# A change to a kernel

A Trainium2 kernel in Tile. Each change is traced through the code before it is run; then its result is given, and at the end why.

## The inputs

From the reference program:

~~~python
D_MODEL = 1024
BATCH = 1
SEQ = 512
DEPTH = 1
D_RNN = 1280
RNN_BLOCKS = 10
RNN_BW = D_RNN // RNN_BLOCKS
CONV_W = 4
LRU_C = 8.0
N_HEADS = 8
HEAD_DIM = 128
D_ATT = N_HEADS * HEAD_DIM
KV_RANK = 256
IDX_HEADS = 8
IDX_DIM = 64
TOPK_MAX = 256
Q_BLOCK = 128
IDX_SCALE = IDX_DIM ** -0.5 * IDX_HEADS ** -0.5
ATT_SCALE = HEAD_DIM ** -0.5
N_GROUPS = 4
EXP_PER_GROUP = 8
N_EXPERTS = N_GROUPS * EXP_PER_GROUP
TOP_K_INNER = 2
D_EXPERT = 512
MOE_BLOCK = 128
N_BRANCH = 2
EPS = 1e-6
SPLITS = (D_RNN, D_RNN, D_ATT, KV_RANK, IDX_HEADS * IDX_DIM, IDX_DIM, IDX_HEADS, N_BRANCH * D_MODEL)
D_IN = sum(SPLITS)
DEPTH_2 = 2
GRID_W = 64
NA_HEADS = 8
NA_HEAD_DIM = 64
NA_WIDTH = NA_HEADS * NA_HEAD_DIM
NA_WIN_ROWS = 8
NA_WIN_COLS = 16
NA_COL_BLOCK = NA_WIN_COLS
NA_KEY_COL_BLOCK = 2 * NA_WIN_COLS
DIFF_HEADS = 4
DIFF_HEAD_DIM = 64
DIFF_QK_WIDTH = DIFF_HEADS * 2 * DIFF_HEAD_DIM
DIFF_V_WIDTH = DIFF_HEADS * 2 * DIFF_HEAD_DIM
MLA_HEADS = 8
MLA_NOPE_DIM = 64
MLA_V_DIM = 64
def setup_inputs(seed=0):
    out = dict(first_inputs(seed))
    for name, value in second_inputs(seed + 1).items():
        if name != "x":
            out[name + "_2"] = value
    return out
def setup_inputs(seed=0):
    import zlib
    import numpy as np
    out = dict(_drawn_inputs(seed))
    spreads = {}
    factors = {'b_mod': 3.206,
     'norm1_g': 5.235,
     'conv_b': 6.79,
     'b_rg_a': 8.0,
     'b_rg_x': 8.0,
     'kv_norm_g': 8.0,
     'norm2_g': 7.306,
     'b_group': 7.373,
     'b_expert': 8.0,
     'final_g': 5.48,
     'b_gate_2': 8.0,
     'na_rpb_2': 8.0,
     'diff_lambda_2': 6.224,
     'diff_subln_g_2': 8.0,
     'mla_q_norm_g_2': 8.0,
     'mla_kv_norm_g_2': 8.0,
     'w_mla_qb_2': 5.013,
     'w_mla_kvb_2': 2.988}
    for name, (base, spread) in spreads.items():
        noise = np.random.default_rng([zlib.crc32(name.encode()), seed]).standard_normal(out[name].shape)
        drawn = base * np.exp(spread * noise) if base else spread * noise
        out[name] = __import__('jax').numpy.asarray(drawn.astype(out[name].dtype))
    for name, factor in factors.items():
        out[name] = (out[name] * factor).astype(out[name].dtype)
    return out
~~~

## The kernel

This version passes the check below. Parts that the changes do not touch are left out, as marked.

~~~python
import math
from contextlib import ExitStack
import numpy as np
import concourse.bass as bass
import concourse.tile as tile
from concourse import mybir
from concourse.bass import ds
F32 = mybir.dt.float32
F32R = mybir.dt.float32r
BF16 = mybir.dt.bfloat16
I32 = mybir.dt.int32
AF = mybir.ActivationFunctionType
OP = mybir.AluOpType
AX = mybir.AxisListType.X
PSUM = bass.MemoryType.PSUM
DRAM = bass.MemoryType.DRAM
T = 512
D = 1024
NEG = -1e30
ALPHA = 4.0 ** 0.25
D_FF = 2816
SHIFT = 20.0
# ... lines 23 to 34 left out
    for i in range(4):
        for q in range(128):
            pos[i, q] = (q % 8) * 64 + 16 * i + q // 8
    for name, rot in (("rope8", 16), ("rope16", 32)):
        half = rot // 2
        inv = np.exp(np.float32(-math.log(500000.0)) * np.arange(half, dtype=np.float32) / np.float32(half)).astype(np.float32)
        ang = (pos[:, :, None] * inv[None, None, :]).astype(np.float32)
        cs = np.stack([np.cos(ang), np.sin(ang)], 0).astype(np.float32)
        c[name] = np.ascontiguousarray(cs.transpose(2, 0, 1, 3))
    m = np.zeros((128, 4, 32), np.float32)
    for n in range(4):
        ks = min(max(16 * n - 8, 0), 32)
        for q in range(128):
            qc = 16 * n + q // 8
            ws = min(max(qc - 8, 0), 48)
            kc = ks + np.arange(32)
            m[q, n] = np.where((kc >= ws) & (kc < ws + 16), 0.0, NEG)
    c["colmask"] = m
    return c
def build(ctx, tc, I, out, dbg=None):
    nc = tc.nc
    V, S, G, PE = nc.vector, nc.scalar, nc.gpsimd, nc.tensor
    cp = ctx.enter_context(tc.tile_pool(name="cp", bufs=1))
    sb = ctx.enter_context(tc.tile_pool(name="sb", bufs=1))
    pp = ctx.enter_context(tc.tile_pool(name="pp", bufs=1, space=PSUM))
    dr = ctx.enter_context(tc.tile_pool(name="dr", bufs=1, space=DRAM))
    load = nc.sync.dma_start
    NB = dict(PG=24, PT=6, SG=5, SA=9, RAW=3, WH=3, WL=3, SM=24)
    uid = [0]
    def t_(shape, dt, tag, name):
        uid[0] += 1
        return sb.tile(shape, dt, tag=tag, bufs=NB[tag], name=f"{name}_{uid[0]}")
    def pg(name, dt=F32R, shape=(128, 2, 512)):
        return t_(list(shape), dt, "PG", name)
    def pt_(name, dt=F32R, shape=(128, 2, 512)):
        return t_(list(shape), dt, "PT", name)
    def weave(*streams):
        live = [[g, n, 0] for g, n in streams]
        while live:
            s = min(live, key=lambda e: e[2] / e[1])
            s[2] += 1
            try:
                next(s[0])
            except StopIteration:
                live.remove(s)
    def pipelined(n, score, out, steps=4):
        late = None
        for h in range(n + 1):
            for i in range(steps):
                if h < n:
                    score(h, i)
                if h:
                    products = out(h - 1, i)
                    rest = late and late()
                    late = products
# ... lines 90 to 94 left out
    def sg(name, w=512, dt=F32):
        return t_([128, w], dt, "SG", name)
    def sa(name, w=512, dt=F32):
        return t_([128, w], dt, "SA", name)
    def sm(name, w, dt=F32):
        return t_([128, w], dt, "SM", name)
    def mmp(name, tag="mm"):
        uid[0] += 1
        return pp.tile([128, 512], F32, tag=tag, bufs=dict(mm=4, tr=3, po=1)[tag], name=f"{name}_{uid[0]}")
    def trp(name):
        return mmp(name, "tr")
    def const(name, shape, dt=F32):
        return cp.tile(list(shape), dt, name=name)
    def f(ap):
        return ap.bitcast(F32)
    def split(hi, lo, src, eng=None):
        S.copy(hi, src)
        (eng or V).tensor_tensor(lo, src, f(hi), OP.subtract)
    def split_sb(hi, lo, src):
        V.tensor_copy(hi, src)
        V.tensor_tensor(lo, src, f(hi), OP.subtract)
    ident = const("ident", [128, 128])
    load(ident, I["k_ident"])
# ... lines 118 to 130 left out
    def columns(specs, tag):
        rows = t_([128, 128], F32, "SG", f"rows{tag}")
        n = 0
        for name, ap, k in specs:
            src = ap.rearrange("(k p) -> k p", p=128) if len(ap.shape) == 1 else \
                ap.rearrange("a (k p) -> (a k) p", p=128)
            nc.scalar.dma_start(rows[n:n + k, :], src)
            n += k
        ps = trp(f"rowst{tag}")
        PE.transpose(ps[:, 0:n], rows[0:n, :], ident[0:n, 0:n])
        cols = const(f"cols{tag}", [128, n])
        V.tensor_copy(cols, ps[:, 0:n])
        n = 0
        for name, ap, k in specs:
            col[name] = cols[:, n:n + k]
            n += k
    columns(R0, "0")
    def rsqrt(v, n):
        y = sm("rsy", n)
        S.activation(y, v, AF.Abs_reciprocal_sqrt)
        t = sm("rst", n)
        V.tensor_tensor(t, y, y, OP.mult)
        V.scalar_tensor_tensor(t, t, -0.5, v, OP.mult, OP.mult)
        V.scalar_tensor_tensor(t, t, 1.5, y, OP.add, OP.mult)
        return t
    def exp_small(out, x, n):
# ... lines 157 to 169 left out
        V.tensor_tensor(out, p, ki.bitcast(F32), OP.mult)
    def bn_part(src, st=None, j=0, k=1):
        if st is None:
            st = sm("bst", 6 * k)
        V.bn_stats(st[:, 6 * j:6 * j + 6], src)
        return st
    def bn_done(st):
        mv = sm("bmv", 2)
        V.bn_aggr(mv, st.rearrange("p (a b) -> p a b", b=6))
        return mv
    def bn(src, n):
        k = -(-n // 512)
        st = None
        for j in range(k):
            st = bn_part(src[:, j * 512:min(n, j * 512 + 512)], st, j, k)
        return bn_done(st)
    def rms_stat(src, n, eps):
        return rms_of(bn(src, n), eps)
    def rms_of(mv, eps):
        v = sm("msq", 1)
        V.scalar_tensor_tensor(v, mv[:, 0:1], mv[:, 0:1], mv[:, 1:2], OP.mult, OP.add)
        V.tensor_scalar(v, v, eps, None, OP.add)
        return rsqrt(v, 1)
    def ln_stat(mv, v):
        r = rsqrt(v, 1)
        nm = sm("bnm", 1)
        V.scalar_tensor_tensor(nm, mv[:, 0:1], -1.0, r, OP.mult, OP.mult)
        return r, nm
    def transposed(tiles, name, evac):
        w = tiles[0].shape[1]
        for k in range(w // 128):
            b = trp(f"{name}{k}")
            for i in range(4):
                PE.transpose(b[:, i * 128:(i + 1) * 128], tiles[i][:, k * 128:(k + 1) * 128], ident)
            evac(k, b)
    def affine_pages(tiles, gcol, bcol, name):
        pages = []
        def ev(k, b):
            s = sg("aff")
            if bcol is None:
                S.activation(s, b, AF.Copy, scale=gcol[:, k:k + 1])
            else:
                S.activation(s, b, AF.Identity, bias=bcol[:, k:k + 1], scale=gcol[:, k:k + 1])
            p = pg(name)
            split_sb(p[:, 0], p[:, 1], s)
            pages.append(p)
        transposed(tiles, name, ev)
        return pages
    def groups(kt, g):
        n = -(-kt // g)
        base, r = divmod(kt, n)
        o, k = [], 0
        for i in range(n):
            w = base + (1 if i < r else 0)
            o.append((k, w))
            k += w
        return o
    def mm3(ps, l, r, start, stop):
        mmk(ps, [(l, r)], start, stop)
    def mmk(ps, pairs, start, stop):
        for n, (l, r) in enumerate(pairs):
            PE.matmul(ps, l[0], r[1], start=start and n == 0, stop=False)
            PE.matmul(ps, l[1], r[0], start=False, stop=False)
        for n, (l, r) in enumerate(pairs):
            PE.matmul(ps, l[0], r[0], start=False, stop=stop and n == len(pairs) - 1)
    def stacked_k(src, name, view=lambda t: t):
        p = pg(name)
        for m in range(2):
            own, other = slice(64 * m, 64 * m + 64), slice(64 - 64 * m, 128 - 64 * m)
            S.copy(view(p[own, m]), src[own])
            V.tensor_tensor(view(p[other, m]), src[own], f(view(p[own, m])), OP.subtract)
        return p
    def stacked_q(src, name, lo=None):
        p = pg(name)
        lo = sa(name, 512, F32R) if lo is None else lo
        for m in range(2):
            own, other = slice(64 * m, 64 * m + 64), slice(64 - 64 * m, 128 - 64 * m)
            S.copy(p[own, m], src[own])
            V.tensor_tensor(lo[own], src[own], f(p[own, m]), OP.subtract)
            G.tensor_copy(p[other, m], f(p[own, m]))
        return p, lo
    def mm_stacked(ps, q, k, m, cols):
        own = slice(64 * m, 64 * m + 64)
        PE.matmul(ps, q[1][own, cols], k[own], start=True, stop=False)
        PE.matmul(ps, q[0][:, m, cols], k, start=False, stop=True)
    class FM:
        def __init__(self, W, xs, base, end, eng=None):
            self.eng = eng
            self.W, self.xs, self.base, self.end = W, xs, base, end
            self.kgs = groups(len(xs), 8)
            self.cur = -1
        def fetch(self, c0):
            gi = (c0 - self.base) // 256
            if gi != self.cur:
                self.cur = gi
                g0 = self.base + gi * 256
                self.g0 = g0
                gw = min(256, self.end - g0)
                self.raws = []
                for k0, g in self.kgs:
                    r = t_([128, g, gw], F32, "RAW", "raw")
                    load(r, self.W[k0 * 128:(k0 + g) * 128, g0:g0 + gw].rearrange("(k p) n -> p k n", p=128))
                    self.raws.append(r)
            return c0 - self.g0
        def early(self, cols, name="fm"):
            o = []
            for fm, c0 in cols:
                o0 = fm.fetch(c0)
                hi = t_([128, 8, 128], F32R, "WH", "wh")
                lo = t_([128, 8, 128], F32R, "WL", "wl")
                split(hi, lo, fm.raws[0][:, :, o0:o0 + 128], fm.eng)
                o.append((mmp(name), hi, lo))
            for tk in (slice(0, 256), slice(256, 512)):
                for ps, hi, lo in o:
                    mmk(ps[:, tk], [((hi[:, k], lo[:, k]), (x[:, 0, tk], x[:, 1, tk])) for k, x in enumerate(self.xs)], True, True)
            return [ps for ps, _, _ in o]
        def tile(self, c0, w=128, name="fm"):
            o = self.fetch(c0)
            ps = mmp(name)
            kt = len(self.xs)
            for (k0, g), raw in zip(self.kgs, self.raws):
                hi = t_([128, g, w], F32R, "WH", "wh")
                lo = t_([128, g, w], F32R, "WL", "wl")
                split(hi, lo, raw[:, :, o:o + w], self.eng)
                xs = self.xs[k0:k0 + g]
                mmk(ps[0:w, :], [((hi[:, k], lo[:, k]), (x[:, 0], x[:, 1])) for k, x in enumerate(xs)],
                    k0 == 0, k0 + g == kt)
            return ps
    class TM:
        def __init__(self, kt, W, c0, n, name="tm", lead=0, tail=0):
            self.kt, self.W, self.c0, self.n, self.name, self.lead, self.tail = kt, W, c0, n, name, lead, tail
            gr = 2048 // n
            raws = [(k, min(gr, kt - k)) for k in range(0, kt, gr)] if n == 512 else groups(kt, gr)
            self.pieces = [(k0, k1, g1) for k0, g in raws for k1, g1 in groups(g, 1024 // n)]
            self.size = dict(raws)
            self.raw = {}
            for p in self.pieces[:lead]:
                self.fetch(p[0])
            self.first = None
        def fetch(self, k0):
            n, g = self.n, self.size[k0]
            if k0 not in self.raw:
                self.raw[k0] = t_([128, g, n], F32, "RAW", "raw")
                load(self.raw[k0], self.W[k0 * 128:(k0 + g) * 128, self.c0:self.c0 + n].rearrange("(k p) n -> p k n", p=128))
            return self.raw[k0]
        def piece(self, p, page=None):
            k0, k1, g1 = p
            raw = self.fetch(k0)
            if page is not None:
                hi, lo = page("wh"), page("wl")
            else:
                hi = t_([128, g1, self.n], F32R, "WH", "wh")
                lo = t_([128, g1, self.n], F32R, "WL", "wl")
            split(hi, lo, raw[:, k1:k1 + g1, :])
            return k0 + k1, g1, hi, lo
        def prepare(self):
            if self.first is None:
                self.first = [self.piece(p) for p in self.pieces[:self.lead]]
            return self
        def run(self, xs, evac, nxt=None):
            n, kt = self.n, self.kt
            pss = [None] * 4
            def products(i, k, g, hi, lo):
                if pss[i] is None:
                    pss[i] = mmp(f"{self.name}{i}")
                tk = slice(i * 128, (i + 1) * 128)
                mmk(pss[i][:, 0:n], [((xs[k + m][:, 0, tk], xs[k + m][:, 1, tk]), (hi[:, m], lo[:, m])) for m in range(g)],
                    k == 0, k + g == kt)
# ... lines 338 to 357 left out
    def dense_tm_g(xs, W, c0, n, evac, name="tm", **k):
        yield from TM(len(xs), W, c0, n, name, **k).run(xs, evac)
    def lagging(gen, later, lag=1):
        for _ in gen:
            while len(later) > lag:
                later.pop(0)()
        while later:
            later.pop(0)()
    def dense_tm(*a, **k):
        for _ in dense_tm_g(*a, **k):
            pass
# ... lines 369 to 380 left out
    for i in range(4):
        sq = t_([128, 1024], F32, "WH", "sq")
        ms = sm("ms", 1)
        S.activation(sq, xt[i], AF.Square, accum_out=ms)
# ... lines 385 to 389 left out
    uT = []
    qps = [mmp("qi") for _ in range(4)]
    PLAN = [(1, 1, 1, 1), (0, 0, 0, 0), (1, 1, 0, 0), (1, 1, 1, 1)]
    def mod_weights(j):
        raws = []
        k0 = 0
        while k0 < 8:
            big = PLAN[j][k0 // 2]
            g = 4 if big else 2
            raw = t_([128, g, 2, 256], F32, "RAW" if big else "PT", "raw")
            for t in range(2):
                load(raw[:, :, t], w_mod[k0 * 128:(k0 + g) * 128, t * 1024 + j * 256:t * 1024 + (j + 1) * 256]
# ... lines 402 to 405 left out
    def index_weights(j):
        raw = pg("qiw", F32)
        load(raw, w_in[j * 256:(j + 1) * 256, 3840:4352].rearrange("(k p) n -> p k n", p=128))
        return raw
    def modulation(j, raws):
        acc = sa("macc")
        a2 = acc.rearrange("p (t n) -> p t n", t=2)
        for k in range(8):
            src = raws[k]
            if k == 0:
                V.tensor_scalar(a2, src, csil[:, 0:1], None, OP.mult)
            else:
                V.scalar_tensor_tensor(a2, src, csil[:, k:k + 1], a2, OP.mult, OP.add)
        return acc
    def modulated_input(j, acc):
        ps = trp("modc")
        for m in range(4):
            PE.matmul(ps[:, m:m + 1], acc[:, m * 128:(m + 1) * 128], ones[:, 0:1], start=True, stop=True)
        c2 = slice(2 * j, 2 * j + 2)
        V.tensor_tensor(modc[:, c2], ps[:, 0:2], col["b_mod"][:, c2], OP.add)
        c8 = slice(8 + 2 * j, 10 + 2 * j)
        V.tensor_tensor(modc[:, c8], ps[:, 2:4], col["b_mod"][:, c8], OP.add)
        V.scalar_tensor_tensor(A1[:, c2], modc[:, c8], 1.0, col["norm1_g"][:, c2], OP.add, OP.mult)
        for k in range(2 * j, 2 * j + 2):
            b = trp("ut")
            for i in range(4):
                PE.transpose(b[:, i * 128:(i + 1) * 128], xt[i][:, k * 128:(k + 1) * 128], ident)
            s = sg("us")
            S.activation(s, b, AF.Identity, bias=modc[:, k:k + 1], scale=A1[:, k:k + 1])
            p = pg("uT")
            split(p[:, 0], p[:, 1], s)
            uT.append(p)
    def index_queries(j, raw):
        hi = t_([128, 2, 512], F32R, "WH", "wh")
        lo = t_([128, 2, 512], F32R, "WL", "wl")
        split(hi, lo, raw, G)
        for m in range(4):
            cs = slice(m * 128, m * 128 + 128)
            mmk(qps[m], [((hi[:, t, cs], lo[:, t, cs]), (uT[2 * j + t][:, 0], uT[2 * j + t][:, 1])) for t in range(2)],
                j == 0, j == 3)
    wm = [mod_weights(0), mod_weights(1)]
    wq, acc = [], []
    for j in range(6):
        if j < 4:
            wq.append(index_weights(j))
            acc.append(modulation(j, wm[j]))
        if j < 2:
            wm.append(mod_weights(j + 2))
        if 0 < j < 5:
            modulated_input(j - 1, acc[j - 1])
        if j > 1:
            index_queries(j - 2, wq[j - 2])
    qiT = []
    for m in range(4):
        if m % 2 == 0:
            ql = pg("qil")
        qiT.append(stacked_q(qps[m], "qiT", ql[:, m % 2]))
    chat = []
    def ev_ckv(i, ps):
        r = rms_stat(ps, 256, 1e-6)
        c = sg("chat", 256)
        S.activation(c, ps, AF.Copy, scale=r)
        chat.append(c)
    dense_tm(uT, w_in, 3584, 256, ev_ckv, "ckv")
    cT = affine_pages(chat, col["kvg"], None, "cT")
    fm = FM(w_in, uT, 4352, 4424)
    ps = fm.tile(4352, 72)
    kif = sg("kif")
    S.copy(kif[0:64], ps[0:64])
    V.tensor_copy(kif[64:128], ps[0:64])
    wif = sg("wif")
    V.tensor_copy(wif[0:8], ps[64:72])
    kiT = stacked_k(kif, "kiT")
    ps = trp("wit")
    for i in range(4):
        PE.transpose(ps[:, i * 8:(i + 1) * 8], wif[0:8, i * 128:(i + 1) * 128], ident[0:8, 0:8])
    wi = const("wi", [128, 32])
    V.tensor_scalar(wi, ps[:, 0:32], 64.0 ** -0.5 * 8.0 ** -0.5, None, OP.mult)
    selp = [pg("selp", F32, (128, 1024)) for _ in range(2)]
    dist = selp[1][:, 512:1024]
    load(dist, I["k_dist"])
    selv = [None, selp[0][:, 0:256], selp[0][:, 256:640], selp[1][:, 0:512]]
    cmask = const("cmask", [128, 128])
    load(cmask, I["k_cmask"])
    sel = [cmask] + selv[1:]
    def index_scores():
        for i in range(1, 4):
            n = 128 * (i + 1)
            a = sel[i]
            for h in range(8):
                ps = trp("idx")
                mm_stacked(ps[:, 0:n], qiT[h // 2], kiT[:, h % 2, 0:n], h % 2, slice(i * 128, (i + 1) * 128))
                rl = sa("rel", n)
                S.activation(rl, ps[:, 0:n], AF.Relu)
                w = wi[:, i * 8 + h:i * 8 + h + 1]
# ... lines 501 to 506 left out
    def top_k(r0, r1):
        for r in range(r0, r1):
            for i in range(1, 4):
                m8 = sm("m8", 8)
                V.max(m8, sel[i])
                V.match_replace(sel[i], m8, sel[i], -3e38)
                yield
        if r1 == 16:
            for i in range(1, 4):
                V.tensor_scalar(sel[i], sel[i], -1e38, NEG, OP.is_gt, OP.mult)
# ... lines 517 to 543 left out
    gate_d = dr.tile([16, 128, 512], F32, name="gate_d")
    gT = []
    def gate(d):
        pga = fma.tile(4424 + 128 * d)
        th = sg("ga")
        S.activation(th, pga, AF.Sigmoid)
        load(gate_d[d], th)
    def rg_first(b, keep):
        wr = sg("rgw", 256).rearrange("p (t n) -> p t n", t=2)
        load(wr[:, 0], I["w_rg_a"][0, b])
        load(wr[:, 1], I["w_rg_x"][0, b])
        w2 = sa("rgh", 512, F32R).rearrange("p (s t n) -> p s t n", s=2, t=2)
        wh, wl = w2[:, 0], w2[:, 1]
        split(wh, wl, wr)
        ps = fmx.tile(128 * b)
        y = sa("xc")
        S.activation(y, ps, AF.Identity, bias=col["conv_b"][:, b:b + 1], scale=col["conv_w"][:, 30 + b:31 + b])
        for k in range(3):
# ... lines 562 to 566 left out
    def rg_gates(b, w2, xc, y, keep):
        wh, wl = w2[:, 0], w2[:, 1]
        pr = trp("rga")
        mm3(pr, (wh[:, 0], wl[:, 0]), (xc[:, 0], xc[:, 1]), True, True)
        pi = trp("rgx")
        mm3(pi, (wh[:, 1], wl[:, 1]), (xc[:, 0], xc[:, 1]), True, True)
        tx = pt_("tx", F32)
        t, gx = tx[:, 0], tx[:, 1]
        S.activation(t, pr, AF.Sigmoid, bias=col["b_rg_a"][:, b:b + 1])
        S.activation(gx, pi, AF.Sigmoid, bias=col["b_rg_x"][:, b:b + 1])
        G.tensor_tensor(gx, gx, y, OP.mult)
        keep.append((b, t, gx))
    def rg_decay(keep):
        ap = pt_("ra", F32)
        for n, (b, t, gx) in enumerate(keep):
# ... lines 582 to 586 left out
            rec = sg("rec")
            V.scalar_tensor_tensor(rec, t, 1.0, a, OP.subtract, OP.mult)
            V.scalar_tensor_tensor(rec, rec, 2.0, a, OP.add, OP.mult)
            V.tensor_scalar(a, rec, 2.0, -1.0, OP.mult, OP.add)
# ... lines 591 to 597 left out
    def rg_last(b, a, u, gx, y):
# ... lines 599 to 604 left out
        ps = fmg.tile(1280 + 128 * b)
        g2 = sg("g2")
        S.activation(g2, ps, AF.Square, scale=math.sqrt(0.044715))
# ... lines 608 to 632 left out
    def chain(*gs):
        for g in gs:
            yield from g
    weave((rg_lru(), 36), (chain(index_scores(), top_k(0, 8)), 50))
    A_d = dr.tile([8, 128, 512], F32, name="A_d")
    fmy = FM(I["w_rnn_out"][0], gT, 0, 1024)
    def branch_a():
        for d in range(8):
            th = sg("ga")
            load(th, gate_d[d])
            pya = fmy.tile(128 * d)
            V.tensor_tensor(th, th, pya, OP.mult)
            load(A_d[d], th)
            yield
    mod_d = dr.tile([4, 1024], F32, name="mod_d")
    def mod_rows(m0, m1):
        for m in range(m0, m1):
            a = pt_("macc", F32, (128, 1024))
            c0 = 2048 + m * 1024
            for k in range(8):
# ... lines 653 to 658 left out
                if k % 2:
                    yield
            for hf in range(2):
                cs = slice(hf * 512, hf * 512 + 512)
                br = sg("bmr", 512)
                load(br[0:1, :], I["b_mod"][:, c0 + hf * 512:c0 + hf * 512 + 512])
                ps = trp("mrow")
                PE.matmul(ps[0:1, :], ones[:, 0:1], a[:, cs], start=True, stop=True)
                V.tensor_tensor(br[0:1, :], br[0:1, :], ps[0:1, :], OP.add)
                if m == 2:
# ... lines 669 to 681 left out
    P_d = dr.tile([16 * 960], F32, name="P_d")
# ... lines 683 to 687 left out
    E_d = dr.tile([8, 16 * 512 + 64], F32, name="E_d")
# ... lines 689 to 694 left out
    Bd = dr.tile([16, 128, 512], F32, name="Bd")
# ... lines 696 to 700 left out
    for l in range(2):
# ... lines 702 to 709 left out
        nlam = const(f"nlam{l}", [128, 1])
        V.tensor_tensor(nlam, ls[:, 1:2], ls[:, 0:1], OP.subtract)
        V.tensor_scalar(nlam, nlam, -lam_inits[l], None, OP.add)
        nlams.append(nlam)
# ... lines 714 to 718 left out
    def queries(h):
        ps = fmq.tile(2560 + 128 * h)
        p = pg("qT")
        split(p[:, 0], p[:, 1], ps)
        qT[h] = p
    def gate_b():
        for d in range(10, 16):
            gate(d)
            yield
    att = []
    kv = {}
    def latent_kv(g):
        raw = t_([128, 2, 2, 256], F32, "RAW", "raw")
        for n, nm in enumerate(("w_uk", "w_uv")):
            load(raw[:, n], I[nm][0].rearrange("(k p) h d -> p k (h d)", p=128)[:, :, g * 256:g * 256 + 256])
        hi = t_([128, 2, 2, 256], F32R, "WH", "wh")
        lo = t_([128, 2, 2, 256], F32R, "WL", "wl")
        split(hi, lo, raw)
        kps, vps = [], []
        for hh in range(2):
            ps = mmp("ak")
            ks = slice(hh * 128, (hh + 1) * 128)
            mmk(ps, [((hi[:, 0, k, ks], lo[:, 0, k, ks]), (cT[k][:, 0], cT[k][:, 1])) for k in range(2)], True, True)
            p = pg("kP")
            split(p[:, 0], p[:, 1], ps)
            kps.append(p)
        for u in range(2):
            ps = mmp("av")
            for m in range(2):
                tk = slice((2 * u + m) * 128, (2 * u + m + 1) * 128)
                mmk(ps[:, m * 256:(m + 1) * 256], [((cT[k][:, 0, tk], cT[k][:, 1, tk]), (hi[:, 1, k], lo[:, 1, k]))
                                                   for k in range(2)], True, True)
            p = pg("vP")
            split(p[:, 0], p[:, 1], ps)
            vps += [p[:, :, 0:256], p[:, :, 256:512]]
        kv[g] = kps, vps
    Pr = {}
    def att_score(h, i):
        if h == 0 and i == 0:
            latent_kv(0)
            queries(0)
        if i == 3 and h < 7:
            queries(h + 1)
        if i == 3 and h % 2 and h < 7:
            latent_kv((h + 1) // 2)
        kP, q = kv[h // 2][0][h % 2], qT[h]
        n = 128 * (i + 1)
        ps = trp("as")
        tk = slice(i * 128, (i + 1) * 128)
        mm3(ps[:, 0:n], (q[:, 0, tk], q[:, 1, tk]), (kP[:, 0, 0:n], kP[:, 1, 0:n]), True, True)
        bm = sa("bm", n)
        V.scalar_tensor_tensor(bm, dist[:, 512 - n:512], 2.0 ** (-(h + 1.0)), sel[i], OP.mult, OP.add)
        V.scalar_tensor_tensor(bm, ps[:, 0:n], 128.0 ** -0.5, bm, OP.mult, OP.add)
        mx = sm("mx", 1)
        V.tensor_reduce(mx, bm, AX, OP.max)
        V.tensor_scalar(mx, mx, -1.0, -SHIFT, OP.mult, OP.add)
        su = sm("su", 1)
        S.activation(bm, bm, AF.Sigmoid, bias=mx, accum_out=su)
        V.reciprocal(su, su)
        V.tensor_scalar(bm, bm, su, None, OP.mult)
        Pr[h, i] = bm
    def att_out(h, j):
        n = 512 - 128 * j
        b = trp("apt")
        for i in range(j, 4):
            PE.transpose(b[:, (i - j) * 128:(i - j + 1) * 128], Pr[h, i][:, j * 128:(j + 1) * 128], ident)
        pt = pt_("pt")
        split(pt[:, 0, 0:n], pt[:, 1, 0:n], b[:, 0:n])
        return lambda: att_products(h, j, pt)
    def att_products(h, j, pt):
        if j == 0:
            Pr["po"] = mmp("ao", "po")
        po, vP = Pr["po"], kv[h // 2][1]
        n = 512 - 128 * j
        hd = slice((h % 2) * 128, (h % 2) * 128 + 128)
        mm3(po[:, j * 128:512], (vP[j][:, 0, hd], vP[j][:, 1, hd]), (pt[:, 0, 0:n], pt[:, 1, 0:n]), j == 0, j == 3)
        if j == 3:
            p = pg("att")
            split(p[:, 0], p[:, 1], po)
            att.append(p)
# ... lines 799 to 801 left out
    for d in range(8):
        ps = fmb.tile(128 * d)
# ... lines 804 to 809 left out
        p = pg("mT")
        hi, lo = (p[:, n].rearrange("p (c r) -> p r c", r=8) for n in range(2))
        split(hi, lo, v.rearrange("p (r c) -> p r c", r=8))
        mT.append(p)
    def row(name, src):
        t = pg(name, F32, (128, 1024))
        load(t, src.partition_broadcast(128))
        return t
    g1R = row("g1R", mod_d[0])
    carved = [None, 1024]
    def carve(name, shape, dt=F32):
        n = int(np.prod(shape[1:]))
        if carved[1] + n > 1024:
            carved[0], carved[1] = carve_pages.pop(0), 0
        a = carved[0][:, carved[1]:carved[1] + n]
        carved[1] += n
        if len(shape) == 3:
            a = a.rearrange("p (a b) -> p a b", b=shape[2])
        elif len(shape) == 4:
            a = a.rearrange("p (a b c) -> p a b c", b=shape[2], c=shape[3])
        return a if dt == F32 else a.bitcast(dt)
    carve_pages = [pg("carve", F32, (128, 1024))]
    for p in carve_pages:
        G.memset(p[:, 0:1], 0.0)
    h1 = []
    xv = I["x"][0].rearrange("(r c) d -> c r d", r=8)
    for i in range(4):
        x = [sa("h1") for _ in range(2)]
        for hf in range(2):
            load(x[hf], xv[16 * i:16 * i + 16, :, hf * 512:hf * 512 + 512])
        h1.append(x)
    iota = carve("iota", [128, 128])
    load(iota, I["k_iota"])
    aid = const("aid", [128, 4, 2])
    load(aid, I["k_aid"])
    trif = sg("trif", 128)
    load(trif, I["k_tri"])
    tri = const("tri", [128, 128], BF16)
    V.tensor_copy(tri, trif)
    oneb = const("oneb", [128, 128], BF16)
    V.memset(oneb, 1.0)
    sh2R = row("sh2R", mod_d[1])
    sc2R = row("sc2R", mod_d[2])
    u2_d = dr.tile([512, 1024], F32, name="u2_d")
    wge = t_([128, 8, 36], F32, "SG", "wge")
    load(wge[:, :, 0:4], I["w_group"][0].rearrange("(k p) n -> p k n", p=128))
    load(wge[:, :, 4:36], I["w_expert"][0].rearrange("(k p) n -> p k n", p=128))
    wgh = t_([128, 8, 36], F32R, "SG", "wgh")
    wgl = t_([128, 8, 36], F32R, "SG", "wgl")
    split_sb(wgh, wgl, wge)
    bge = const("bge", [36, 1])
    load(bge[0:4, :], I["b_group"].rearrange("o n -> n o"))
    load(bge[4:36, :], I["b_expert"].rearrange("o n -> n o"))
    lg = mmp("lg", "po")
    u2 = []
    sts, hss, later = {}, {}, []
    def ev_mix(hf):
        cs = slice(hf * 512, hf * 512 + 512)
        def ev(i, ps):
            t = sg("mixt")
            V.tensor_tensor(t, ps, g1R[:, cs], OP.mult)
            V.tensor_tensor(h1[i][hf], h1[i][hf], t, OP.add)
            sts[i] = bn_part(h1[i][hf], sts.get(i), hf, 2)
            if hf == 0:
                hss[i] = pt_("u2", F32, (128, 1024))
            G.tensor_tensor(hss[i][:, cs], h1[i][hf], sc2R[:, cs], OP.mult)
            if hf:
                modulated(i)
        return ev
    def modulated(i):
        r = rms_of(bn_done(sts[i]), 1e-6)
        u = hss[i]
        for hf in range(2):
            cs = slice(hf * 512, hf * 512 + 512)
            V.scalar_tensor_tensor(u[:, cs], u[:, cs], r, sh2R[:, cs], OP.mult, OP.add)
        later.append(lambda: logits(i, u))
    def logits(i, u):
# ... lines 887 to 889 left out
        for q in range(2):
            b = trp("u2t")
            for k in range(4):
                PE.transpose(b[:, k * 128:(k + 1) * 128], u[:, (4 * q + k) * 128:(4 * q + k + 1) * 128], ident)
            p = pt_("u2T")
            split(p[:, 0], p[:, 1], b)
            for k in range(4):
                cs = slice(k * 128, k * 128 + 128)
                ks.append(((wgh[:, 4 * q + k], wgl[:, 4 * q + k]), (p[:, 0, cs], p[:, 1, cs])))
        mmk(lg[0:36, i * 128:(i + 1) * 128], ks, True, True)
    for hf in range(2):
        lagging(dense_tm_g(mT, I["w_out"][0], hf * 512, 512, ev_mix(hf), "mix", tail=3 * hf), later, 2)
    rio = carve("rio", [128, 32])
    V.tensor_scalar(rio, iota[:, 0:32], -1.0, 32.0, OP.mult, OP.add)
    lgs = sg("lgs")
    S.activation(lgs[0:36, :], lg[0:36, :], AF.Identity, bias=bge)
    ps = trp("lgt")
    for i in range(4):
        PE.transpose(ps[:, i * 36:(i + 1) * 36], lgs[0:36, i * 128:(i + 1) * 128], ident[0:36, 0:36])
    lt = carve("lt", [128, 4, 36])
    V.tensor_copy(lt, ps[:, 0:144].rearrange("p (i n) -> p i n", n=36))
    def bc(ap, n):
        return ap.unsqueeze(2).to_broadcast([128, 4, n])
    def br(ap, n):
        return ap.unsqueeze(1).to_broadcast([128, 4, n])
    def first_max(vals, n, name, oh):
        mx = carve(name + "m", [128, 4])
        V.tensor_reduce(mx, vals, AX, OP.max)
        V.tensor_tensor(oh, vals, bc(mx, n), OP.is_equal)
        V.tensor_tensor(oh, oh, br(rio[:, 0:n], n), OP.mult)
        ix = carve(name + "i", [128, 4])
        V.tensor_reduce(ix, oh, AX, OP.max)
        V.tensor_tensor(oh, oh, bc(ix, n), OP.is_equal)
        return mx
# ... lines 924 to 937 left out
    ps = trp("rank")
    for i in range(4):
        for k in range(i + 1):
            PE.matmul(ps[:, i * 32:(i + 1) * 32], tri if k == i else oneb, ob[:, k], start=k == 0, stop=k == i)
    for k in range(4):
        PE.matmul(ps[:, 128:160], oneb, ob[:, k], start=k == 0, stop=k == 3)
    cnt = const("cnt", [128, 1])
    V.tensor_reduce(cnt, ps[:, 128:160], AX, OP.max)
# ... lines 946 to 957 left out
    def slots(tiles, base, n):
# ... lines 959 to 963 left out
        R = pt_("R", F32R, (128, 8, 128))
        V.tensor_tensor(R[:, :, 0:n], iota[:, 0:n].unsqueeze(1).to_broadcast([128, 8, n]),
                        rb.rearrange("p i j -> p (i j)").unsqueeze(2).to_broadcast([128, 8, n]), OP.is_equal)
        ps = trp("slots")
# ... lines 968 to 975 left out
        def gates():
            ps = trp("slotg")
            for m in range(8):
                PE.matmul(ps[0:n, 0:64], R[:, m, 0:n], payg[:, m // 2, m % 2], start=m == 0, stop=m == 7)
            a = sg("sg", 64)[0:n]
            V.tensor_copy(a, ps[0:n, 0:64])
            V.tensor_tensor(gt, a[:, 0:32], a[:, 32:64], OP.add)
        return tok, ids, gt, gates
    CAP = 64
# ... lines 985 to 1045 left out
    def with_eps(mv, eps):
        v = sm("bvr", 1)
        V.tensor_scalar(v, mv[:, 1:2], eps, None, OP.add)
        return v
    def rows_of(t):
        return lambda i: t[i * 128:(i + 1) * 128, :]
    Y_d = dr.tile([1024, 1024], F32, name="Y_d")
    NG = 2
# ... lines 1054 to 1058 left out
        G.indirect_dma_start(out=xg[0:n], out_offset=None, in_=u2_d[:, :],
                             in_offset=bass.IndirectOffsetOnAxis(ap=tokc, axis=0), bounds_check=511, oob_is_err=False)
# ... lines 1061 to 1073 left out
    def expert_in(W1, W3, n, xh, xl):
# ... lines 1075 to 1090 left out
        return hd
    def expert_out(hd, W2, idc, gtc, late=False, last=False):
        n = idc.shape[0]
        b = trp("hdt")
# ... lines 1095 to 1098 left out
        py = [mmp("e2")[0:n] for _ in range(2)]
# ... lines 1100 to 1124 left out
        G.indirect_dma_start(out=Y_d[:, :], out_offset=bass.IndirectOffsetOnAxis(ap=idc, axis=0), in_=y,
                             in_offset=None, bounds_check=1023, oob_is_err=False)
    def nav_weights(l):
        return TM(8, I["w_in_2"][l], 1024, 512, "nav", lead=3)
    g2R = row("g2R", mod_d[3])
    Yv = Y_d.rearrange("(t j) d -> t j d", j=2)
    xres = [dr.tile([512, 1024], F32, name=f"xres{n}") for n in range(4)]
# ... lines 1132 to 1155 left out
                def w(nm):
                    return I[nm][0, ds(e, 1)].rearrange("o k n -> (o k) n")
# ... lines 1158 to 1163 left out
    def softmax_row(ps, scale, dst, n=512):
        mx = sm("mx", 1)
        V.tensor_reduce(mx, ps, AX, OP.max)
        V.tensor_scalar(mx, mx, -scale, -SHIFT, OP.mult, OP.add)
        su = sm("su", 1)
        S.activation(dst, ps, AF.Sigmoid, bias=mx, scale=scale, accum_out=su)
        V.reciprocal(su, su)
        return su
    def p_transposed(Ps, j, name):
        b = trp(name)
        for i in range(4):
            PE.transpose(b[:, i * 128:(i + 1) * 128], Ps[i][:, j * 128:(j + 1) * 128], ident)
        p = pt_("pt")
        split(p[:, 0], p[:, 1], b)
        return p
# ... lines 1179 to 1191 left out
    def layer(l, xT, nav_tm, x_in, x_mid, x_out):
        w_in2 = I["w_in_2"][l]
        m_d = dr.tile([8, 128, 512], F32, name=f"m_d{l}")
        t_d = dr.tile([24, 128, 512], F32, name=f"t_d{l}")
# ... lines 1196 to 1198 left out
        def na_qk(j):
            ps = fq.tile(128 * j)
            naq.append(stacked_q(ps, "naq"))
            ps = fk.tile(512 + 128 * j)
            nak.append(stacked_k(ps.rearrange("p (c r) -> p c r", r=8), "nak", lambda t: t.rearrange("p (r c) -> p c r", c=64)))
        nav = {}
        def ev_nav(i, ps):
            p = pg("nav")
            split(p[:, 0], p[:, 1], ps)
            nav[i * 128] = p
        for _ in nav_tm.run(xT, ev_nav):
# ... lines 1210 to 1217 left out
        def na_score(u, _):
# ... lines 1219 to 1247 left out
            P = sa("naP")
# ... lines 1249 to 1252 left out
        def na_av(u, _):
            b = trp("napt")
            for c in range(4):
                PE.transpose(b[:, c * 128:(c + 1) * 128], nP[u][:, c * 128:(c + 1) * 128], ident)
            pt = pt_("napt")
            split(pt[:, 0], pt[:, 1], b)
            return lambda: na_products(u, pt)
# ... lines 1260 to 1282 left out
        def gate(b, d):
            ps = fgs[b].tile(3744 + 1024 * b + 128 * d)
            th = sg("bg")
            c = l * 24 + b * 8 + d
            S.activation(th, ps, AF.Sigmoid, bias=col["b_gate"][:, c:c + 1])
            return th
        def gates(b, dst, ds_=range(8)):
            for d in ds_:
                load(t_d[dst + d], gate(b, d))
                yield
        def branch(b, xs, src, mT=None):
            fb = FM(I["w_branch_2"][l, b], xs, 0, 1024)
            for d in range(8):
                th = sg("tl")
                load(th, t_d[src + d])
                pb = fb.tile(128 * d)
# ... lines 1299 to 1316 left out
                def ev_df(i, ps, t4=t4):
                    S.copy(t4[i], ps)
# ... lines 1319 to 1322 left out
                def ev_t(k, b, pages=pages, nm=nm):
                    pages.append(stacked_q(b, nm) if nm == "dfq" else stacked_k(b, nm))
# ... lines 1325 to 1327 left out
            def ev_dv(i, ps):
                p = pg("dfv")
                split(p[:, 0], p[:, 1], ps)
                dfv.append(p)
# ... lines 1332 to 1335 left out
        def df_score(h, i):
# ... lines 1337 to 1341 left out
            for m in range(2):
                ps = trp("dfs")
                mm_stacked(ps, q, kk[:, m], m, tk)
                e = sa("dfe") if m else dP[h, i // 2][:, i % 2]
                su = softmax_row(ps, 0.125, e)
                es.append((e, su))
# ... lines 1348 to 1351 left out
        def df_av(h, j):
            pt = p_transposed([dP[h, i // 2][:, i % 2] for i in range(4)], j, "dfpt")
            return lambda: df_products(h, j, pt)
        def df_products(h, j, pt):
            if j == 0:
                dP["po"] = mmp("dfo", "po")
            po = dP["po"]
            hc = slice(h * 128, h * 128 + 128)
            mm3(po, (dfv[j][:, 0, hc], dfv[j][:, 1, hc]), (pt[:, 0], pt[:, 1]), j == 0, j == 3)
            if j == 3:
                sq = sa("dfsq")
                S.activation(sq, po, AF.Square)
                o = sa("dfoc")
                S.copy(o, po)
                return lambda: df_norm(o, sq)
        def df_norm(o, sq):
            pm = trp("dfm")
            PE.matmul(pm, ones, sq, start=True, stop=True)
            V.tensor_scalar(sq, pm, 1.0 / 128, 1e-6, OP.mult, OP.add)
            y = sa("dfr")
            S.activation(y, sq, AF.Abs_reciprocal_sqrt)
            V.tensor_tensor(sq, sq, y, OP.mult)
# ... lines 1374 to 1380 left out
        def mla_project_q(filler):
            chat = []
            def ev_cq(i, ps):
                r = rms_stat(ps, 384, 1e-6)
                c = sg("cq", 384)
                S.activation(c, ps, AF.Copy, scale=r)
                chat.append(c)
            yield from dense_tm_g(xT, w_in2, 3072, 384, ev_cq, "mcq")
            next(filler)
            yield
            lat["cqT"] = affine_pages(chat, col["qng"][:, 3 * l:3 * l + 3], None, "cqT")
        def mla_project_kv(filler):
# ... lines 1393 to 1395 left out
            def ev_ckv(i, ps):
                r = rms_stat(ps[:, 0:256], 256, 1e-6)
                c = sg("ckv", 256)
                S.activation(c, ps[:, 0:256], AF.Copy, scale=r)
                chat2.append(c)
                S.copy(krt[:, i * 32:(i + 1) * 32], ps[:, 256:288])
# ... lines 1402 to 1407 left out
            for i in range(4):
                PE.transpose(b[0:32, i * 128:(i + 1) * 128], krt[:, i * 32:(i + 1) * 32], ident)
            krf = sg("krf")
            S.copy(krf[64:96], b[0:32])
# ... lines 1412 to 1415 left out
        def mla_kv():
# ... lines 1417 to 1419 left out
            for tt in (1, 0):
                raw = t_([128, 2, 8, 64], F32, "RAW", "raw")
                for k in range(2):
                    load(raw[:, k], wkv[:, k, tt])
                hi = t_([128, 2, 512], F32R, "WH", "wh")
                lo = t_([128, 2, 512], F32R, "WL", "wl")
                split(hi, lo, raw.rearrange("p k h d -> p k (h d)"))
                for i in range(4):
                    ps = mmp("mkv")
                    tk = slice(i * 128, (i + 1) * 128)
                    for k in range(2):
                        if tt:
# ... lines 1432 to 1443 left out
        def mla_q(hg):
            qbs = [pg("qb", F32, (128, 2, 384)) for _ in range(2)]
            qb = [qbs[i // 2][:, i % 2] for i in range(4)]
            def ev_qb(i, ps):
                S.copy(qb[i], ps)
            yield from dense_tm_g(lat["cqT"], I["w_mla_qb_2"][l], hg * 384, 384, ev_qb, "qb")
            for i in range(2):
                rope_rows(qbs[i].rearrange("p i (h d) -> p i h d", d=96), 64, 16, rope16, 4, 2 * i, 2)
            lat["qb", hg] = qb
            yield
        mla_out = []
        mP = {}
        def mla_qk(h):
            krP, kf4, qb = lat["krP"], lat["kf"], lat["qb", h // 4]
            b = trp("qbt")
            for j in range(4):
                PE.transpose(b[0:96, j * 128:(j + 1) * 128], qb[j][:, (h % 4) * 96:(h % 4 + 1) * 96], ident)
            q = pt_("mq")
            split(q[0:96, 0], q[0:96, 1], b[0:96])
            kk = pt_("mk")
            load(f(kk[0:64]), f(kf4[h // 2][64 * (h % 2):64 * (h % 2) + 64]))
            load(f(kk[64:96]), f(krP[64:96]))
            mP["qk", h] = q, kk
        def mla_score(h, i):
            if h == 0 and i == 0:
                mla_qk(0)
            if i == 1 and h < 7:
                mla_qk(h + 1)
            q, kk = mP["qk", h]
            tk = slice(i * 128, (i + 1) * 128)
            ps = mmp("ms")
            mm3(ps, (q[0:96, 0, tk], q[0:96, 1, tk]), (kk[0:96, 0], kk[0:96, 1]), True, True)
            if h % 3 == 2:
                if i == 0:
                    mP["raw"] = t_([128, 4, 512], F32, "RAW", "mraw")
                e = mP["raw"][:, i]
            else:
                e = sa("me")
            su = softmax_row(ps, 96.0 ** -0.5, e)
            if i % 2:
                S.activation(e, e, AF.Copy, scale=su)
            else:
                V.tensor_scalar(e, e, su, None, OP.mult)
            mP[h, i] = e
        def mla_av(h, j):
            pt = p_transposed([mP[h, i] for i in range(4)], j, "mpt")
            return lambda: mla_products(h, j, pt)
        def mla_products(h, j, pt):
            if j == 0:
                mP["po"] = mmp("mo", "po")
            po, mv = mP["po"], lat["mv"]
            def small():
                PE.matmul(po[0:64], mv[j][:, h, 0], pt[:, 1], start=False, stop=False)
            if j:
                small()
            PE.matmul(po, mv[j][:, h].rearrange("p s d -> p (s d)"), pt[:, 0], start=j == 0, stop=j == 3)
            if j == 0:
                small()
            if j == 3:
                if h % 2 == 0:
                    mP["of"] = sa("mof")
                of = mP["of"]
                of = of[64 * (h % 2):64 * (h % 2) + 64]
                S.copy(of, po[64:128])
                V.tensor_tensor(of, po[0:64], of, OP.add)
                of = mP["of"]
                if h % 2:
                    p = pg("mla_out")
# ... lines 1512 to 1515 left out
        for _ in df_project():
# ... lines 1517 to 1521 left out
        for _ in branch(2, mla_out, 8, mT):
            pass
        def residual(xs, W, src, name, norm, nxt=None):
            vs, sts, later = [], {}, []
            for i in range(4):
                v = pg("res", F32, (128, 1024))
                load(v, src[i * 128:(i + 1) * 128, :])
                vs.append(v)
            for hf in range(2):
                cs = slice(hf * 512, hf * 512 + 512)
                def ev(i, ps, cs=cs, hf=hf):
                    v = vs[i]
                    V.scalar_tensor_tensor(v[:, cs], v[:, cs], ALPHA, ps, OP.mult, OP.add)
                    sts[i] = bn_part(v[:, cs], sts.get(i), hf, 2)
                    if hf:
                        mv = bn_done(sts[i])
                        norm(i, v, mv, with_eps(mv, 1e-5), later)
                tm = TM(len(xs), W, hf * 512, 512, name, tail=4 * hf)
                lagging(tm.run(xs, ev, nxt if hf else None), later)
            return tm.next
        norm, xT = normalizer(col["ln1_g"][:, 8 * l:8 * l + 8], col["ln1_b"][:, 8 * l:8 * l + 8], I["ln1_g_2"][l], I["ln1_b_2"][l], rows_of(x_mid))
# ... lines 1543 to 1547 left out
        for j in range(22):
            pgt = first.pop(0) if j < 2 else fgt.tile(128 * j)
# ... lines 1550 to 1552 left out
            pup = first.pop(0) if j < 1 else fup.tile(D_FF + 128 * j)
# ... lines 1554 to 1568 left out
            fgR = row("fgR", I["final_g"])
    norm, xT = normalizer(col["ln_in_g"], col["ln_in_b"], I["ln_in_g_2"], I["ln_in_b_2"], rows_of(xres[0]))
    for i in range(4):
        y = ys[i]
        a = y[0]
        (G if i else V).tensor_tensor(a, a, y[1], OP.add)
        for hf in range(2):
            V.tensor_tensor(a[:, hf * 512:hf * 512 + 512], a[:, hf * 512:hf * 512 + 512], h1[i][hf], OP.add)
        ms = sm("ssq", 1)
        S.activation(y[1], a, AF.Square, accum_out=ms)
        V.tensor_tensor(a, a, fgR, OP.mult)
        mv = bn(a, 1024)
        v = sm("msq", 1)
        V.tensor_scalar(v, ms, 1e-5 / 1024, 1e-11, OP.mult, OP.add)
        V.tensor_tensor(v, v, mv[:, 1:2], OP.add)
        norm(i, a, mv, v)
    xT, nav_tm = layer(0, xT, nav_tm, xres[0], xres[1], rows_of(xres[2]))
    o4 = out.rearrange("o (r c) d -> c (o r) d", r=8)
    layer(1, xT, nav_tm, xres[2], xres[3], lambda i: o4[16 * i:16 * i + 16])
_NAMES = ['x', 'c', 'w_mod', 'b_mod', 'norm1_g', 'w_in', 'conv_w', 'conv_b', 'w_rg_a', 'b_rg_a', 'w_rg_x', 'b_rg_x',
          'lru_lambda', 'kv_norm_g', 'w_uk', 'w_uv', 'w_rnn_out', 'w_att_out', 'w_out', 'norm2_g', 'w_group', 'b_group',
          'w_expert', 'b_expert', 'moe_w1', 'moe_w3', 'moe_w2', 'final_g', 'ln_in_g_2', 'ln_in_b_2', 'w_in_2', 'b_gate_2',
          'na_rpb_2', 'diff_lambda_2', 'diff_subln_g_2', 'mla_q_norm_g_2', 'mla_kv_norm_g_2', 'w_mla_qb_2',
          'w_mla_kvb_2', 'w_branch_2', 'w_out_2', 'ln1_g_2', 'ln1_b_2', 'w_ffn_in_2', 'w_ffn_out_2', 'ln2_g_2', 'ln2_b_2']
def kernel(**inputs):
    import concourse.bacc as _bacc
    from concourse.bass_utils import run_bass_kernel_spmd as _run
    nc = _bacc.Bacc("TRN2", target_bir_lowering=False, num_devices=1)
    arrays, aps = {}, {}
    def add(key, a):
        a = np.ascontiguousarray(a)
        arrays[f"in_{key}_dram"] = a
        aps[key] = nc.dram_tensor(f"in_{key}_dram", a.shape, mybir.dt.from_np(a.dtype), kind="ExternalInput").ap()
    for name in _NAMES:
        add(name, inputs[name])
    for name, a in constants().items():
        add("k_" + name, a)
    out = nc.dram_tensor("out_0_dram", (1, T, D), F32, kind="ExternalOutput").ap()
    with tile.TileContext(nc) as tc, ExitStack() as ctx:
        build(ctx, tc, aps, out)
    r = _run(nc, [arrays], core_ids=[0])
    return r.results[0]["out_0_dram"]
~~~

## The check

Each version is built for the chip and then run in the instruction-level simulator with its race detector on. The run must end, and the outputs must be finite and agree with the reference within bounds. A version can fail by a data race, a semaphore race, a deadlock, NaN or inf, wrong values, a read of memory that it has not written, or a refusal by the build. The simulator fills memory that was never written with NaN and refuses most reads of bytes that still belong to an earlier tile. Tile gives a tile its slot at its first write; tiles of one tag take their slots in the order in which the code first writes them, while other ready work may be reordered; a deadlock over slots is found when the kernel is built.

## Change 1, to the kernel above

~~~diff
--- before.py
+++ after.py
@@ -59,7 +59,7 @@
     pp = ctx.enter_context(tc.tile_pool(name="pp", bufs=1, space=PSUM))
     dr = ctx.enter_context(tc.tile_pool(name="dr", bufs=1, space=DRAM))
     load = nc.sync.dma_start
-    NB = dict(PG=24, PT=6, SG=5, SA=9, RAW=3, WH=3, WL=3, SM=24)
+    NB = dict(PG=24, PT=6, SG=5, SA=7, LO=4, RAW=3, WH=3, WL=3, SM=24)
     uid = [0]
     def t_(shape, dt, tag, name):
         uid[0] += 1
@@ -239,18 +239,18 @@
             S.copy(view(p[own, m]), src[own])
             V.tensor_tensor(view(p[other, m]), src[own], f(view(p[own, m])), OP.subtract)
         return p
-    def stacked_q(src, name, lo=None):
+    def stacked_q(src, name):
         p = pg(name)
-        lo = sa(name, 512, F32R) if lo is None else lo
+        lo = t_([128, 2, 512], F32R, "LO", name)
         for m in range(2):
             own, other = slice(64 * m, 64 * m + 64), slice(64 - 64 * m, 128 - 64 * m)
             S.copy(p[own, m], src[own])
-            V.tensor_tensor(lo[own], src[own], f(p[own, m]), OP.subtract)
+            V.tensor_tensor(lo[own, m], src[own], f(p[own, m]), OP.subtract)
+            G.tensor_copy(lo[other, m], f(lo[own, m]))
             G.tensor_copy(p[other, m], f(p[own, m]))
         return p, lo
     def mm_stacked(ps, q, k, m, cols):
-        own = slice(64 * m, 64 * m + 64)
-        PE.matmul(ps, q[1][own, cols], k[own], start=True, stop=False)
+        PE.matmul(ps, q[1][:, m, cols], k, start=True, stop=False)
         PE.matmul(ps, q[0][:, m, cols], k, start=False, stop=True)
     class FM:
         def __init__(self, W, xs, base, end, eng=None):
@@ -457,9 +457,7 @@
             index_queries(j - 2, wq[j - 2])
     qiT = []
     for m in range(4):
-        if m % 2 == 0:
-            ql = pg("qil")
-        qiT.append(stacked_q(qps[m], "qiT", ql[:, m % 2]))
+        qiT.append(stacked_q(qps[m], "qiT"))
     chat = []
     def ev_ckv(i, ps):
         r = rms_stat(ps, 256, 1e-6)
@@ -766,7 +764,9 @@
         ps = trp("as")
         tk = slice(i * 128, (i + 1) * 128)
         mm3(ps[:, 0:n], (q[:, 0, tk], q[:, 1, tk]), (kP[:, 0, 0:n], kP[:, 1, 0:n]), True, True)
-        bm = sa("bm", n)
+        if i % 2 == 0:
+            Pr["bm"] = t_([128, 2, 512], F32, "LO", "bm")
+        bm = Pr["bm"][:, i % 2, 0:n]
         V.scalar_tensor_tensor(bm, dist[:, 512 - n:512], 2.0 ** (-(h + 1.0)), sel[i], OP.mult, OP.add)
         V.scalar_tensor_tensor(bm, ps[:, 0:n], 128.0 ** -0.5, bm, OP.mult, OP.add)
         mx = sm("mx", 1)
@@ -834,7 +834,8 @@
     h1 = []
     xv = I["x"][0].rearrange("(r c) d -> c r d", r=8)
     for i in range(4):
-        x = [sa("h1") for _ in range(2)]
+        x = t_([128, 2, 512], F32, "LO", "h1")
+        x = [x[:, hf] for hf in range(2)]
         for hf in range(2):
             load(x[hf], xv[16 * i:16 * i + 16, :, hf * 512:hf * 512 + 512])
         h1.append(x)
@@ -1473,12 +1474,9 @@
             tk = slice(i * 128, (i + 1) * 128)
             ps = mmp("ms")
             mm3(ps, (q[0:96, 0, tk], q[0:96, 1, tk]), (kk[0:96, 0], kk[0:96, 1]), True, True)
-            if h % 3 == 2:
-                if i == 0:
-                    mP["raw"] = t_([128, 4, 512], F32, "RAW", "mraw")
-                e = mP["raw"][:, i]
-            else:
-                e = sa("me")
+            if i % 2 == 0:
+                mP["e"] = t_([128, 2, 512], F32, "LO", "me")
+            e = mP["e"][:, i % 2]
             su = softmax_row(ps, 96.0 ** -0.5, e)
             if i % 2:
                 S.activation(e, e, AF.Copy, scale=su)
@@ -1593,7 +1591,7 @@
 def kernel(**inputs):
     import concourse.bacc as _bacc
     from concourse.bass_utils import run_bass_kernel_spmd as _run
-    nc = _bacc.Bacc("TRN2", target_bir_lowering=False, num_devices=1)
+    nc = _bacc.Bacc("TRN2", target_bir_lowering=False, num_devices=1, dynamic_dma_scratch_size=4096)
     arrays, aps = {}, {}
     def add(key, a):
         a = np.ascontiguousarray(a)
~~~

### Trace

1. Diff hunks in order.
- `NB`: SA 9→7, new tag LO with 4 slots.
- `stacked_q`: the `lo` argument goes. `lo` becomes a `[128, 2, 512]` F32R LO tile, written at `lo[own, m]` by V and at `lo[other, m]` by G.
- `mm_stacked`: the first matmul reads all 128 partitions of `q[1][:, m, cols]` and of `k`.
- `qiT`: page `qil` (PG, two of them) goes.
- `att_score`: `bm` becomes half of a LO pair made at even `i`.
- `h1`: four LO tiles instead of eight SA tiles.
- `mla_score`: `e` becomes half of a LO pair; `mraw` (RAW) goes.
- `kernel`: `dynamic_dma_scratch_size=4096`.

2. Space. An SA slot is 512×4 = 2048 B, so two fewer give back 4096 B. A LO slot is 2×512×4 = 4096 B, so four take 16384 B. Net growth is 12288 B per partition. The Trainium skill (SBUF) puts the descriptor scratch at 16 KiB per partition; 16384 − 4096 = 12288 B comes back. If the builder's default equals that size, the sum is exactly zero. PG, RAW and the other tags keep their slot counts. `mraw` was `[128,4,512]` = 8192 B; another RAW tile, `[128, 2, 2, 256]` in `latent_kv`, is 4096 B, and `mod_weights` has g=4: 4×2×256×4 = 8192 B, so the slot maximum does not grow.

3. Can the smaller scratch hold the descriptors? The visible SWDGE users are the gather into `xg[0:n]` and the scatter from `y`. With `CAP = 64` each moves rows of 4096 B, on the order of 64 row descriptors per side at 16 B each, or 128 with a larger n. One side of 128 descriptors is 2048 B in total, while the ring area spans 4096 B on each of 16 partitions. The visible loads are on sync and scalar, which use no such ring. No overflow follows from the printed lines.

4. Algebra of `mm_stacked`. For m=0, `own` is 0:64 and `other` 64:128. `stacked_k` puts k_hi on own and k_lo on other. `q[0][:, 0]` holds q_hi on both halves. `lo[0:64, 0]` = q_lo, and `lo[64:128, 0]` is its copy. The first matmul gives q_lo·k_hi + q_lo·k_lo, the second q_hi·k_hi + q_hi·k_lo. Formerly the q_lo·k_lo term was missing; now the product is complete and slightly more accurate. For m=1, own is 64:128, copied down to 0:64; the same sum results.
Is every byte of `lo` written? The m=0 and m=1 trips cover both halves of both planes, four writes in all, so no NaN is read.

5. Operand legality. `G.tensor_copy(lo[other, m], f(lo[own, m]))` reads and writes SBUF only, so the rule that GpSimd cannot touch PSUM holds. Source and destination start at partitions 0 and 64, and it reads what V wrote, on another engine, with Tile's dependency between them. The output dtype is F32R, as the matmul operand was before. `V.tensor_tensor(lo[own, m], src[own], f(p[own, m]))` has one PSUM input, `src`, and one SBUF input. Both matmuls now use K=128 and write the same bank in order, start on the first only: one accumulation group, with the bits cleared once.

6. Shapes at callers. `index_scores` passes `kiT[:, h % 2, 0:n]`, 128 partitions; `df_score` passes `kk[:, m]` and the pair `q`. The `na_score` body is left out; whether it reaches `naq[..][1]` only through `mm_stacked` cannot be seen.

7. LO slots in the index phase: `qiT` takes slots 1–4, m=0..3. Their last readers are the i=3 matmuls of `index_scores`, woven with `rg_lru`, and the woven call ends before attention. No fifth LO tile is first written in that window on the printed lines.

8. LO slots in attention. Each `pipelined` step calls `score(h, i)`, then `out(h-1, i)`. At h=0: two pairs, A and B. At h=1, i=0: C; i=2: D; `att_out(0, 3)` at i=3 is the last transpose of A/B, and transposes are issued inside `att_out`, not in the delayed lambda. At h=2, i=0 the new pair needs A, whose readers `att_out(0, 0)` are already written. B's last reader is `att_out(0, 3)`, also earlier. Four slots suffice, h=7 likewise; `out(7, ·)` has no new score.
Do widths match? `bm` is `[:, i % 2, 0:n]`, n=128(i+1); `att_out` reads column block j with j ≤ i, inside n. Key `"bm"` does not collide with tuple keys or `"po"`.

9. `h1`: four tiles, one per i, loaded after the last attention head in code order. Their slots come free from `bm` of heads 6 and 7. They live until the `ys` loop adds `h1[i][hf]`. Between those lines, no printed `stacked_q`, `bm` or `e` is made. `naq` follows in `layer`, after that loop, so its four wait on finished readers. Each row of `x = [x[:, hf] ...]` is a `[128, 512]` view, the same shape as before.

10. Layer phase. Can `dfq` (4 LO) and MLA's pairs (4 LO) be live together? The scheduling lines around `df_project` are partly left out. The old code bounds it: MLA heads 0 and 1 both took SA, four each, eight at `mla_score(1, 3)`. Adding four `dfq` lo tiles would have been 12 against the former 9, and no release could have come if their readers lay later. The same count separates `naq` from MLA. `naq` with `dfq` was 8 of the old 9 before any `naP` or `dfe`. The `na` stream with `df_project` is not printed, but one slot for both `naP` heads would be tight. So the old budget strongly suggests separate periods.
MLA itself: two pairs per head, the two of head h−1 live while head h writes; `mla_av(h-2, 3)` was written at step (h−1, 3). Four slots again close it. `e` is 512 wide, fully written by the Sigmoid before the transpose.

11. SA at 7. Attention, h1, MLA, naq and dfq all left SA, so those phases lose 4 to 8 users for two slots. The index phase differs: its `lo` was in PG, so SA really falls from 9 to 7 there. Visible users are `rgh` and `xc` per block, and `rel` per index head. `rg_decay` works on pairs (one `ra` page, two halves); even if two `xc` and two `rgh` were held, with `rel` they would make 5. Anything more, such as a second pair in flight, sits in the omitted parts of `rg_first`, `rg_decay`, `rg_last` and `rg_lru`: if one group ahead held two more `xc`, it would reach 7. An eighth holder could be a slot deadlock, but no printed line shows it. In `modulation`, at most two `macc` live.

12. Weighing. No certain fault emerged. The remaining possible ones rank as: a slot deadlock on SA in the recurrence phase, then a LO overlap in `layer`, then a scratch too small. The riskiest new access is the full-partition read of `q[1][:, m, cols]`; it closes with `G.tensor_copy(lo[other, m], f(lo[own, m]))`. The forecast is that the version should pass.

Verdict before the run: it passes the check (chance of passing: 77 in 100).

### Result

The version passed the check. It also gave the right result on a Trainium2 chip.

## Why change 1 passed

A near version deadlocked:

~~~text
DeadlockException: Deadlock detected!
Tile h1_983_4998 (needed by I-5000, InstDMACopy from kernel.py::837) is waiting for a slot of tag 'SA' of pool 'sb' (bufs=6); all of that tag's slots are held by h1_977_4986, h1_978_4987, h1_979_4990, h1_980_4991, h1_981_4994, h1_982_4995.
Tile w2r_1285_6469 (needed by I-6470, InstDMACopy from kernel.py::1101) is waiting for a slot of tag 'RAW' of pool 'sb' (bufs=3); all of that tag's slots are held by w2r_1147_5920, w2r_1193_6103, w2r_1239_6286.
Tile wh_1094_5709 (needed by I-5711, InstTensorCopy from kernel.py::111) is waiting for a slot of tag 'WH' of pool 'sb' (bufs=3); all of that tag's slots are held by wh_1085_5673, wh_1088_5685, wh_1091_5697.
[cut]
~~~

From that version to this one:

~~~diff
--- before.py
+++ after.py
@@ -60,5 +60,5 @@
     dr = ctx.enter_context(tc.tile_pool(name="dr", bufs=1, space=DRAM))
     load = nc.sync.dma_start
-    NB = dict(PG=24, PT=6, SG=5, SA=6, LO=4, RAW=3, WH=3, WL=3, SM=24)
+    NB = dict(PG=24, PT=6, SG=5, SA=7, LO=4, RAW=3, WH=3, WL=3, SM=24)
     uid = [0]
     def t_(shape, dt, tag, name):
@@ -765,5 +765,7 @@
         tk = slice(i * 128, (i + 1) * 128)
         mm3(ps[:, 0:n], (q[:, 0, tk], q[:, 1, tk]), (kP[:, 0, 0:n], kP[:, 1, 0:n]), True, True)
-        bm = sa("bm", n)
+        if i % 2 == 0:
+            Pr["bm"] = t_([128, 2, 512], F32, "LO", "bm")
+        bm = Pr["bm"][:, i % 2, 0:n]
         V.scalar_tensor_tensor(bm, dist[:, 512 - n:512], 2.0 ** (-(h + 1.0)), sel[i], OP.mult, OP.add)
         V.scalar_tensor_tensor(bm, ps[:, 0:n], 128.0 ** -0.5, bm, OP.mult, OP.add)
@@ -833,5 +835,6 @@
     xv = I["x"][0].rearrange("(r c) d -> c r d", r=8)
     for i in range(4):
-        x = [sa("h1") for _ in range(2)]
+        x = t_([128, 2, 512], F32, "LO", "h1")
+        x = [x[:, hf] for hf in range(2)]
         for hf in range(2):
             load(x[hf], xv[16 * i:16 * i + 16, :, hf * 512:hf * 512 + 512])
@@ -1472,10 +1475,7 @@
             ps = mmp("ms")
             mm3(ps, (q[0:96, 0, tk], q[0:96, 1, tk]), (kk[0:96, 0], kk[0:96, 1]), True, True)
-            if h % 3 == 2:
-                if i == 0:
-                    mP["raw"] = t_([128, 4, 512], F32, "RAW", "mraw")
-                e = mP["raw"][:, i]
-            else:
-                e = sa("me")
+            if i % 2 == 0:
+                mP["e"] = t_([128, 2, 512], F32, "LO", "me")
+            e = mP["e"][:, i % 2]
             su = softmax_row(ps, 96.0 ** -0.5, e)
             if i % 2:
~~~

The `h1` tiles are the tightest place. They are loaded before the expert phase and last read in the final loop by `V.tensor_tensor(a[:, hf * 512:hf * 512 + 512], a[:, hf * 512:hf * 512 + 512], h1[i][hf], OP.add)`, so none can be released early.

The near version still had `x = [sa("h1") for _ in range(2)]` over four `i`: eight SA tiles against six slots. Its message shows exactly that: `h1_983_4998`, the seventh, waits while `h1_977_4986` to `h1_982_4995` hold all six. The RAW and WH waits it prints next are likely consequences.

Raising SA to 7 alone would still leave eight tiles for seven slots (not run). The line that holds is `x = t_([128, 2, 512], F32, "LO", "h1")`: four tiles for four LO slots. The earlier kernel was protected by `SA=9`.

Those four slots are free by then. Attention pairs need at most three at once, because `att_out` reads only `for i in range(j, 4)`. In MLA `p_transposed` reads all four rows for every `j`, so two heads make four pairs, exactly LO=4. The rule, that a tile keeps its slot until its last access, is Tile's; the code's tags and the message show which tiles share and hold the slots.

The trace in hindsight. The forecast was right. Step 9 decided it: four `h1` tiles, live until the `ys` loop, in four LO slots.

Step 8 is false in its words "`att_out(0, 3)` at i=3 is the last transpose of A/B" and "A, whose readers `att_out(0, 0)`": A holds rows 0 and 1, read by `att_out(0, 0)` and `att_out(0, 1)`; only B reaches `att_out(0, 3)`. At most three pairs are live, so its conclusion stands.

Steps 6, 10 and 11 rested on left-out lines, step 10 partly on inference from the old budget and step 11 on a guessed group ahead. Step 2 assumed the builder's default scratch size. The result settles those slot, space and scratch doubts.

To carry over. When long-lived tiles move between tags while slot counts change, count the tiles live together up to their last printed reader against the new count of each tag, and check that the earlier holders of the new tag are finished.
